# A change to a kernel

A Trainium2 kernel in Tile. Each change is traced through the code before it is run; then its result is given, and at the end why.

## The inputs

From the reference program:

~~~python
D_MODEL = 1024
BATCH = 1
SEQ = 256
DEPTH = 2
D_MIX = D_MODEL
HEAD_DIM = 64
A_HEADS = 4
A_WIDTH = A_HEADS * HEAD_DIM
A_CHUNK = 128
B_HEADS = 8
B_DK = 64
B_DV = 64
B_WIDTH = B_HEADS * B_DV
B_CONV = 4
B_CHUNK = 64
C_HEADS = 4
C_DK = 32
C_DV = 64
C_KEY = C_HEADS * C_DK
C_WIDTH = C_HEADS * C_DV
C_RANK = 16
C_TAU = 16.0
C_CHUNK = 64
D_FF = 2816
ALPHA = (2.0 * DEPTH) ** 0.25
BETA_INIT = (8.0 * DEPTH) ** -0.25
EPS = 1e-5
SPLITS = (A_WIDTH, A_WIDTH,
          3 * B_WIDTH, B_WIDTH, B_HEADS, B_HEADS,
          C_KEY, C_KEY, C_WIDTH, C_WIDTH, C_RANK)
D_IN = sum(SPLITS)
DEPTH_2 = 1
MIX_WIDTH = D_MODEL
A_WIDTH_2 = MIX_WIDTH // 2
B_WIDTH_2 = MIX_WIDTH - A_WIDTH_2
A_HEADS_2 = A_WIDTH_2 // HEAD_DIM
B_HEADS_2 = B_WIDTH_2 // (2 * HEAD_DIM)
DIL_PATTERNS = ((128, 1), (512, 4), (2048, 16))
BAND_BLOCK = 128
Q_BLOCK = 128
N_EXPERTS = 32
TOP_K = 4
D_FF_2 = D_MODEL
SWIGLU_LIMIT = 7.0
SWIGLU_ALPHA = 1.702
MOE_BLOCK = 128
RMS_EPS = 1e-6
def setup_inputs(seed=0):
    out = dict(first_inputs(seed))
    for name, value in second_inputs(seed + 1).items():
        if name != "x":
            out[name + "_2"] = value
    return out
def setup_inputs(seed=0):
    import zlib
    import numpy as np
    out = dict(_drawn_inputs(seed))
    spreads = {}
    factors = {'sgu_ln_g': 5.6,
     'sgu_ln_b': 8.0,
     'gla_gate_up': 2.705,
     'gla_gate_b': 5.015,
     'gla_norm_g': 2.787,
     'norm1_g_2': 3.433,
     'a_q_norm_g_2': 8.0,
     'a_k_norm_g_2': 8.0,
     'b_q_norm_g_2': 6.852,
     'b_k_norm_g_2': 6.672,
     'lambda_q1_2': 62.232,
     'lambda_k1_2': 200.0,
     'lambda_q2_2': 3.185,
     'diff_norm_g_2': 4.298,
     'b_router_2': 17.279,
     'b_gate_up_2': 38.856,
     'b_down_2': 48.944,
     'norm2_g_2': 2.814}
    for name, (base, spread) in spreads.items():
        noise = np.random.default_rng([zlib.crc32(name.encode()), seed]).standard_normal(out[name].shape)
        drawn = base * np.exp(spread * noise) if base else spread * noise
        out[name] = jnp.asarray(drawn.astype(out[name].dtype))
    for name, factor in factors.items():
        out[name] = (out[name] * factor).astype(out[name].dtype)
    return out
~~~

## The kernel

This version passes the check below. Parts that the changes do not touch are left out, as marked.

~~~python
import itertools
import math
from contextlib import ExitStack
import concourse.bass as bass
import concourse.tile as tile
from concourse import mybir
from concourse._compat import with_exitstack
F32 = mybir.dt.float32
F32R = mybir.dt.float32r
AF = mybir.ActivationFunctionType
OP = mybir.AluOpType
AX = mybir.AxisListType
PSUM = bass.MemoryType.PSUM
P = 128
D = 1024
KD = D // P
# ... lines 17 to 21 left out
def drain(steps):
    for _ in steps:
# ... lines 24 to 26 left out
class Kernel:
# ... lines 28 to 45 left out
    def n(self, s):
        self.uid += 1
        return f"{s}_{self.uid}"
# ... lines 49 to 52 left out
    def consts(self):
# ... lines 54 to 57 left out
        self.xT = self.xp.tile([P, KD, 2 * T], F32R, tag="xT", name="xT")
# ... lines 59 to 81 left out
        self.after = c.tile([P, P], F32, name="after")
        nc.vector.scalar_tensor_tensor(self.after, io, 0.0, self.same, op0=OP.is_lt, op1=OP.mult)
# ... lines 84 to 125 left out
    def up_block(self, w, ab, h, l):
        nc = self.nc
        for k in range(KD):
            nc.tensor.matmul(w[:, ab], h[:, k], self.xT[:, k], start=(k == 0), stop=False)
            nc.tensor.matmul(w[:, ab, :T], l[:, k], self.xT[:, k, :T], start=False, stop=(k == KD - 1))
    def conv_block(self, w, h, l):
        mm = self.nc.tensor.matmul
        for k in range(KD):
# ... lines 134 to 136 left out
            mm(w, l[:, k], xh, start=False, stop=(k == KD - 1))
    def up_block_t(self, w, ab, h, l, t):
        half = lambda x: x.rearrange("p (s i) -> p s i", s=2)[:, :, t * P : (t + 1) * P]
        for k in range(KD):
            self.nc.tensor.matmul(half(w[:, ab]), h[:, k], half(self.xT[:, k]), start=(k == 0), stop=False)
            self.nc.tensor.matmul(half(w[:, ab]), l[:, k], half(self.xT[:, k]), start=False, stop=(k == KD - 1))
# ... lines 143 to 175 left out
    def to_T(self, src, t, ks=range(KD), psum=None):
# ... lines 177 to 189 left out
    def residual(self, acc, t, scale):
        for q in range(2):
            x = self.xn[t][:, q * 512 : (q + 1) * 512]
            self.nc.vector.scalar_tensor_tensor(acc[q], x, scale, acc[q], op0=OP.mult, op1=OP.add)
    def add_norm(self, pool, t, acc, eps, g, b, y):
        nc = self.nc
        st = pool.tile([P, 2, 6], F32, tag="ln_s", name=self.n("st"), bufs=2)
        for h in range(2):
            nc.vector.bn_stats(st[:, h], acc[h])
# ... lines 199 to 202 left out
        for h, s in enumerate(hs):
            nc.vector.scalar_tensor_tensor(y[:, s], acc[h], mv[:, 0:1], g[:, s], op0=OP.subtract, op1=OP.mult)
# ... lines 205 to 215 left out
    def ffn(self, w1, w3, w2, ln_g, ln_b, defer=2, extra=2, ahead=None, then=None, hook={}, after=None):
# ... lines 217 to 220 left out
        with self.tc.tile_pool(name=self.n("ffn"), bufs=2, reuse_waits="tile") as pool:
            acc = [[self.bank() for _ in range(2)] for _ in range(2)]
# ... lines 223 to 245 left out
            def products(gT, j, t, q, h, l, first, stop):
                gh = gT[:, j, t * P : (t + 1) * P]
                gl = gT[:, j, T + t * P : T + (t + 1) * P]
                mm = lambda g, w, start, stop: nc.tensor.matmul(acc[t][q], g, w[:, 0, q * 512 : (q + 1) * 512], start=start, stop=stop, skip_group_check=True)
# ... lines 250 to 252 left out
            def down(c, gT):
# ... lines 254 to 256 left out
                for j in range(2):
                    h, l = self.split(r[:, j : j + 1], pools=pools if c >= NCH - extra else None)
                    if late:
                        kept.append((gT, j, h, l))
                    for t in range(1 if late else 2):
                        for q in range(2):
                            products(gT, j, t, q, h, l, c == 0 and j == 0, (c in (0, NCH - 1)) and j == 1)
                        if c == 0 and j == 1:
                            self.residual(acc[t], t, 2.0 * ALPHA)
            def norm(t):
                self.add_norm(pool, t, acc[t], 4e-5, g_row, b_row, pool.tile([P, D], F32, tag="ln_y", name=self.n("y"), bufs=1))
            kept, prev = [], None
            for c in range(NCH):
# ... lines 270 to 273 left out
                hook.get(c, lambda: None)()
# ... lines 275 to 303 left out
    def natural(self, srcs, n, parts=None):
        w, hl = self.wide(), list(parts or ())
        def products(ks, t):
            for k in ks:
# ... lines 308 to 312 left out
                self.nc.tensor.matmul(w[:, t, :n], xl, h, start=False, stop=(k == KD - 1))
        if parts:
            for t in range(2):
                products(range(KD), t)
# ... lines 317 to 351 left out
    def mixing(self, l, ahead, after):
        nc, a, tc = self.nc, self.a, self.tc
        cols = lambda c0, c1: a["w_in"][l][:, c0:c1]
        with tc.tile_pool(name=self.n("mix"), bufs=1, reuse_waits="tile") as mp, tc.tile_pool(name=self.n("md"), bufs=1, space=bass.MemoryType.DRAM) as dp:
# ... lines 356 to 377 left out
            next(gla)
            zs = [mp.tile([P, 512], F32, name=f"zs{t}") for t in range(2)]
            sgu = self.sgu(cols)
            def gates():
# ... lines 382 to 385 left out
                yield
            acc = []
            def out(ks):
                acc.extend(self.wide() for _ in range(2))
                for k0 in ks:
                    for t in range(2):
                        self.to_T(self.mix[t], t, range(k0, k0 + 2))
                    yield from self.out_gemm(acc, a["w_out"][l], self.xT, (k0,), k0 == ks[0], False, ALPHA)
            fill = itertools.chain(gla, sgu, gates(), out((0, 6)))
            rest = lambda: next(fill, None)
# ... lines 396 to 406 left out
            def products(ks, t, qs):
                for k in ks:
                    xh, xl = (self.xT[:, k, at + t * P : at + (t + 1) * P] for at in (0, T))
                    for q in qs:
                        h, lo = (x[:, 0, q * 512 : (q + 1) * 512] for x in hl[k - 2])
                        for x, w, stop in ((xh, h, False), (xh, lo, False), (xl, h, k == 5)):
                            nc.tensor.matmul(acc[t][:, q], x, w, start=False, stop=stop, skip_group_check=True)
            def norm(t):
                self.add_norm(mp, t, [acc[t][:, 0], acc[t][:, 1]], 1e-5, g_row, b_row, self.b4("y"))
# ... lines 416 to 437 left out
    def out_gemm(self, acc, w, xT, ks, first, last, scale=None, gain=None):
        nc = self.nc
        for k0 in ks:
# ... lines 441 to 443 left out
            for j in range(2):
# ... lines 445 to 448 left out
                for t in range(2):
                    xh = xT[:, k, t * P : (t + 1) * P]
                    xl = xT[:, k, T + t * P : T + (t + 1) * P]
                    mm = lambda q, x, w, start, stop: nc.tensor.matmul(acc[t][:, q], x, w[:, 0, q * 512 : (q + 1) * 512], start=start, stop=stop, skip_group_check=True)
# ... lines 453 to 456 left out
                    if closed:
                        self.residual([acc[t][:, 0], acc[t][:, 1]], t, scale)
                self.beside()
                yield
# ... lines 461 to 473 left out
    def sgu(self, cols):
# ... lines 475 to 478 left out
        for t in range(2):
# ... lines 480 to 489 left out
            uvs.append(uv)
        yield
        for t in range(2):
# ... lines 493 to 500 left out
            yield
# ... lines 502 to 510 left out
    def gla(self, n1, vr):
# ... lines 512 to 550 left out
        yield
# ... lines 552 to 564 left out
        yield
        S = [None] * 4
        for n in range(3):
            t, c = n // 2, n % 2
            r = slice(c * 64, c * 64 + 64)
            b = self.bank()
            nc.tensor.matmul(b[:, :256], kdec[r, t], vr[t][r, 0:256], start=True, stop=True)
            S[n + 1] = mp.tile([P, 256], F32, tag="gS", name=self.n("gS"), bufs=3)
            nc.vector.tensor_tensor(S[n + 1].rearrange("p (h i) -> p h i", h=4), b[:, :256].rearrange("p (h i) -> p h i", h=4),
                                    hd[:, :, None].to_broadcast([P, 4, 64]), op=OP.mult)
            if n:
                nc.vector.scalar_tensor_tensor(S[n + 1], S[n], eb[:, n * 64 + 63 : n * 64 + 64], S[n + 1], op0=OP.mult, op1=OP.add)
        yield
        for t in range(2):
            b = self.bank()
            for c in range(2):
                n = 2 * t + c
                r = slice(c * 64, c * 64 + 64)
                if n:
                    nc.tensor.matmul(b[r, :256], qd[:, n * 64 : n * 64 + 64], S[n], start=True, stop=False, skip_group_check=True)
                for h in range(4):
                    nc.tensor.matmul(b[r, h * 64 : h * 64 + 64], pT[r, t * 256 + h * 64 : t * 256 + h * 64 + 64], vr[t][r, h * 64 : h * 64 + 64],
                                     start=(n == 0 and h == 0), stop=True, skip_group_check=True)
            o = self.b2("go")[:, :256]
            nc.scalar.activation(o, b[:, :256], AF.Copy)
            self.gate_out(o, vr[t][:, 256:512], 4, self.mix[t][:, 768:1024])
            yield
    def conv(self, cols, b0, eng=None):
        nc, mp = self.nc, self.mp
        cw = lambda k, blk: self.pcol[:, k * 12 + blk : k * 12 + blk + 1]
        eng = eng or nc.vector
        o = self.b4("cv").rearrange("p (b i) -> p b i", b=4)
        for half in range(2):
            blk = b0 + 2 * half
            r = self.piece(cols(512 + blk * P, 512 + (blk + 2) * P).rearrange("(k p) f -> p k f", p=P))
            w = self.wide()
            for j in range(2):
                self.conv_block(w[:, 0, j * T : (j + 1) * T], *self.split(r[:, :, j * P : (j + 1) * P]))
            self.beside()
            pre = self.b2("pre").rearrange("p (b i) -> p b i", b=2)
            nc.scalar.activation(pre, w[:, 0].rearrange("p (b i) -> p b i", b=2), AF.Copy)
            cv = self.b2("cv").rearrange("p (b i) -> p b i", b=2)
            for j in range(2):
                eng.tensor_scalar(cv[:, j], pre[:, j], cw(3, blk + j), None, op0=OP.mult)
                for i in range(3):
                    eng.scalar_tensor_tensor(cv[:, j, 3 - i :], pre[:, j, : T - 3 + i], cw(i, blk + j), cv[:, j, 3 - i :], op0=OP.mult, op1=OP.add)
            nc.scalar.activation(o[:, 2 * half : 2 * half + 2], cv, AF.Silu)
        return o
    def unit(self, x, bias):
        nc = self.nc
        sq = self.b4("sq").rearrange("p (b i) -> p b i", b=4)
        nc.scalar.activation(sq, x, AF.Square)
        rs = self.b4("rs").rearrange("p (b i) -> p b i", b=4)
        for q in range(2):
            b = self.bank()
            for j in range(2):
                nc.tensor.matmul(b[:, j * T : (j + 1) * T], self.same, sq[:, 2 * q + j], start=True, stop=True)
            nc.scalar.activation(rs[:, 2 * q : 2 * q + 2], b.rearrange("p (b i) -> p b i", b=2), AF.Ln, bias=self.e6)
        nc.scalar.activation(rs, rs, AF.Exp, scale=-0.5, bias=bias)
        out = []
        for t in range(2):
            out.append(self.held("KQ", "KQ", 4).rearrange("p (b i) -> p b i", b=4))
            ts = slice(t * P, (t + 1) * P)
            nc.vector.tensor_tensor(out[t], x[:, :, ts], rs[:, :, ts], op=OP.mult)
        return out
    def ada_start(self):
        nc, a, sp = self.nc, self.a, self.modp
        ct = sp.tile([P, P], F32, name="ct")
        nc.gpsimd.memset(ct, 0.0)
        nc.gpsimd.dma_start(ct[0:8, :], a["c_2"].rearrange("o (k p) -> (o k) p", p=P))
        yield
        b = self.wide()[:, 0]
        nc.tensor.transpose(b[:, :P], ct, self.ident)
        sc = sp.tile([P, 8], F32, name="sc")
        nc.scalar.activation(sc, b[:, :8], AF.Silu)
        self.sc, self.mod = sc, []
    def ada(self, r, pool):
        nc, a, sp = self.nc, self.a, self.modp
        if r == 0:
            yield from self.ada_start()
        m = sp.tile([P, 512], F32, name=f"mod{r}")
        br = sp.tile([P, 512], F32, tag="modt", name=f"bada{r}")
# ... lines 647 to 663 stand in the diff
        nc.vector.tensor_tensor(m, w, br, op=OP.add)
        self.mod.append(m)
        yield
    def gain_rows(self, A, name, scratch):
        self.row_into(scratch, self.a[name])
        yield
        self.nc.vector.scalar_tensor_tensor(A, A, 1.0, scratch, op0=OP.add, op1=OP.mult)
        yield
    def mod_out(self):
        self.mods = self.ctx.enter_context(self.tc.tile_pool(name="mods", bufs=1, space=bass.MemoryType.DRAM)).tile([3, 4, 512], F32, name="mods")
        for r, m in enumerate(self.mod):
            for j in range(4):
                self.nc.gpsimd.dma_start(self.mods[r, j : j + 1], m[32 * j : 32 * j + 1, :])
    def mod_row(self, r, ix):
        src = self.mods[ix // 2, 2 * (ix % 2) : 2 * (ix % 2) + 2].rearrange("a f -> (a f)")
        self.nc.gpsimd.dma_start(r, bass.AP(tensor=src.tensor, offset=src.offset, ap=[[0, P], [1, D]]))
        return r
    def second_consts(self, sp):
        nc = self.nc
        I32 = mybir.dt.int32
        self.biasA = sp.tile([P, 8, 384], F32, name="biasA")
        self.biasB = sp.tile([P, 4, 384], F32, name="biasB")
        di, mi = (self.biasB[:, i].bitcast(I32) for i in range(2))
        tmp = self.raw.tile([P, 2048], F32, tag="raw", name=self.n("raw"))
        d, cnt, mf, neg, ln = (tmp[:, i * 384 : (i + 1) * 384] for i in range(5))
        nc.gpsimd.iota(di[:, 0:128], pattern=[[-1, 128]], base=0, channel_multiplier=1)
        nc.gpsimd.iota(di[:, 128:384], pattern=[[-1, 256]], base=128, channel_multiplier=1)
        nc.vector.tensor_copy(d, di)
        nc.vector.tensor_scalar(cnt, d, 128.0, None, op0=OP.is_le)
        for m in (3, 15):
            nc.vector.tensor_scalar(mi, di, m, None, op0=OP.bitwise_and)
            nc.vector.tensor_copy(mf, mi)
            nc.vector.scalar_tensor_tensor(cnt, mf, 0.0, cnt, op0=OP.is_equal, op1=OP.add)
        nc.vector.tensor_scalar(neg, d, 0.0, -1e30, op0=OP.is_lt, op1=OP.mult)
        nc.vector.tensor_scalar(ln, cnt, 1.0, -1e30, op0=OP.is_lt, op1=OP.mult)
        nc.vector.tensor_tensor(ln, ln, neg, op=OP.add)
        for at, val in ((2.0, math.log(2.0)), (3.0, math.log(1.5))):
            nc.vector.tensor_scalar(mf, cnt, at, val, op0=OP.is_ge, op1=OP.mult)
            nc.vector.tensor_tensor(ln, ln, mf, op=OP.add)
        for h in range(8):
            nc.vector.scalar_tensor_tensor(self.biasA[:, h], d, -(2.0 ** -(h + 1)), ln, op0=OP.mult, op1=OP.add)
        for h in range(4):
            nc.vector.scalar_tensor_tensor(self.biasB[:, h], d, -(2.0 ** (-2 * (h + 1))), neg, op0=OP.mult, op1=OP.add)
    def mod_norm(self, t, src, A, B, h, sq, psum=None):
        nc = self.nc
        ss = self.sp.tile([P, 1], F32, tag="mn_s", name=self.n("mn_s"), bufs=2)
        nc.scalar.activation(sq, src, AF.Square, accum_out=ss)
        r = self.rstd(self.sp, ss, 1e-6, scale=1.0 / D)
        hs = [slice(q * 512, (q + 1) * 512) for q in range(2)]
        for s in hs:
            nc.vector.tensor_tensor(h[:, s], src[:, s], A[:, s], op=OP.mult)
        for s in hs:
            nc.vector.scalar_tensor_tensor(h[:, s], h[:, s], r, B[:, s], op0=OP.mult, op1=OP.add)
        self.to_T(h, t, psum=psum)
    def attention_loads(self, ap):
        nc, a = self.nc, self.a
        gt = ap.tile([P, P], F32, name="gt")
        nc.gpsimd.memset(gt, 0.0)
        for i, name in enumerate(("a_q_norm_g_2", "a_k_norm_g_2", "b_q_norm_g_2", "b_k_norm_g_2")):
            for c in range(2):
                nc.gpsimd.dma_start(gt[i : i + 1, c * 64 : c * 64 + 64], a[name])
        lq = ap.tile([P, 4, 64], F32, name="lq")
        for i, name in enumerate(("lambda_q1_2", "lambda_k1_2", "lambda_q2_2", "lambda_k2_2")):
            self.row_into(lq[:, i], a[name][0])
        dg = self.rows(ap, a["diff_norm_g_2"][0], 128, "dg")
        self.att_par = gt, lq, dg
    def route_loads(self, pool, scratch):
        nc, a = self.nc, self.a
        wr = scratch.tile([P, KD, 32], F32, name="wr")
        nc.gpsimd.dma_start(wr, a["w_router_2"][0].rearrange("(k p) e -> p k e", p=P))
        br = self.rows(pool, a["b_router_2"][0], 32, "br")
        w = pool.tile([P, KD, 2, 32], F32R, name="wrs")
        nc.scalar.activation(w[:, :, 0], wr, AF.Copy)
        nc.vector.tensor_tensor(w[:, :, 1], wr, w[:, :, 0].bitcast(F32), op=OP.subtract)
        self.route_par = br, w.rearrange("p k s e -> p k (s e)")
    def attention(self, after_norm, rb, ob, NE, N2, ahead):
        nc, a = self.nc, self.a
        with self.tc.tile_pool(name="att", bufs=1, reuse_waits="tile") as ap:
            gt, lq, dg = self.att_par
            xT2 = ap.tile([P, KD, 2 * T], F32R, name="xT2")
# ... lines 744 to 746 left out
            self.beside = lambda: stages.pop(0)() if stages else None
            self.rows2 = after_norm()
            gain2 = self.gain_rows(self.rows2[0], "norm2_g_2", rb.tile([P, D], F32, tag="sq", name="gain2"))
            next(gain2)
# ... lines 751 to 753 left out
            next(gain2)
# ... lines 755 to 859 left out
            def at(*steps):
                stages.append(lambda: [f(*x) for f, *x in steps])
# ... lines 862 to 881 left out
            acc = [self.wide() for _ in range(2)]
            at((a_scores, 1)), at((a_values, 0)), at((a_scores, 2)), at((a_values, 1), (a_scores, 3))
            at((a_values, 2)), at((a_values, 3))
            drain(self.out_gemm(acc, a["w_out_2"][0], xT2, (4, 6, 0), True, False, 1.0, g1))
            r = self.scaled(self.piece(a["w_out_2"][0][2 * P : 4 * P, :].rearrange("(k p) f -> p k f", p=P)), g1)
            hl = [self.split(r[:, j : j + 1]) for j in range(2)]
            for t in range(2):
                for q in range(2):
                    for k in (2, 3):
                        xh, xl = (xT2[:, k, o + t * P : o + (t + 1) * P] for o in (0, T))
                        h, lo = (x[:, 0, q * 512 : (q + 1) * 512] for x in hl[k - 2])
                        for x, w, stop in ((xh, h, False), (xh, lo, False), (xl, h, k == 3)):
                            nc.tensor.matmul(acc[t][:, q], x, w, start=False, stop=stop, skip_group_check=True)
        return acc
# ... lines 896 to 899 left out
        self.before = c.tile([P, P], F32, name="before")
        nc.vector.tensor_tensor(self.before, self.causal, self.ident, op=OP.subtract)
# ... lines 902 to 905 left out
    def route(self, mp, acc, rb, N2):
# ... lines 907 to 911 left out
        self.xT = mp.tile([P, KD, 2 * T], F32R, name="xT3")
# ... lines 913 to 916 left out
        for t in range(2):
            src = acc[t].rearrange("p a b -> p (a b)")
            self.mod_norm(t, src, *rows, h2[t], rb.tile([P, D], F32, tag="sq", name=self.n("sq")))
            for k in range(KD):
                for i, at in enumerate((0, T)):
                    x = self.xT[:, k, at + t * P : at + (t + 1) * P]
                    nc.tensor.matmul(w[:, t].rearrange("p s e -> p (s e)"), x, wr[:, k], start=(k + i == 0), stop=(k + i == KD))
# ... lines 924 to 970 left out
    def moe_order(self):
        gu, dn = self.a["w_gate_up_2"][0], self.a["w_down_2"][0]
        for e in range(33):
            if e < 32:
                yield from (gu[e][k * P : (k + 1) * P, :].rearrange("(o p) f -> p o f", p=P) for k in range(KD))
            if e:
                yield from (dn[e - 1][q * 256 : (q + 1) * 256, :].rearrange("(k p) f -> p k f", p=P) for q in range(4))
    def moe_slots(self, ne, n2):
        while True:
            for _ in range(ne):
                yield self.rawE.tile([P, 2048], F32, tag="rawE", name=self.n("rawm"))
            x = self.xp.tile([P, 2, 2048], F32, tag="xT", name=self.n("rawm"))
            for i in range(2):
                yield x[:, i]
            for _ in range(4):
                yield self.raw.tile([P, 2048], F32, tag="raw", name=self.n("rawm"))
            for _ in range(n2):
                yield self.raw2.tile([P, 2048], F32, tag="raw2", name=self.n("rawm"))
    def prefetch(self, n, queue=None):
        for _ in range(n):
            src, r = next(self.order), next(self.slots)
            v = r.rearrange("p (k f) -> p k f", k=src.shape[1])
            (queue or self.nc.sync).dma_start(v, src)
            self.ready.append(v)
    def moe_piece(self, src):
# ... lines 996 to 1002 left out
        return self.ready.pop(0)
    def gather(self, place, n):
        nc, mo = self.nc, self.mo2
        XT = mo.tile([P, KD, 4 * 64], F32, tag="XT", name=self.n("XT"), bufs=2)[:, :, : n * 64]
# ... lines 1007 to 1009 left out
        for k0 in range(0, KD, 4):
# ... lines 1011 to 1021 left out
    def gated(self, oh, gate, n):
        G = []
        for t in range(2):
# ... lines 1025 to 1027 left out
            G.append(g)
        return G
    def gate_up(self, src, sel, XT):
        nc, mo = self.nc, self.mo2
        gu = self.wide()
        for k in range(KD):
# ... lines 1034 to 1051 left out
    def down(self, src, sel, act, G, acc, first, last):
# ... lines 1053 to 1074 left out
        for t in range(2):
            for c in range(2):
                r = slice(c * 64, c * 64 + 64)
                nc.tensor.matmul(acc[t][c], GT[r, t * P : (t + 1) * P], y[r, :], start=first, stop=first or last, skip_group_check=True)
        if first:
            for t in range(2):
                self.residual(acc[t], t, 1.0)
    def overflow(self, acc):
        nc, tc, a, mo = self.nc, self.tc, self.a, self.mo2
        most = nc.values_load(self.cnt[0:1, 32:33], min_val=0, max_val=T)
        with tc.If(most > 64):
            with tc.For_i(0, 32, 1) as e:
                have = nc.values_load(self.cnt[0:1, bass.ds(e, 1)], min_val=0, max_val=T)
                def part(r):
                    sel = mo.tile([P, 64], F32, tag="osel", name=self.n("osel"))
                    nc.vector.tensor_copy(sel, self.eye32[:, bass.ds(e, 1)].to_broadcast([P, 64]))
                    pl = mo.tile([P, 2, 1], F32, tag="opl", name=self.n("opl"))
                    gt = mo.tile([P, 2, 1], F32, tag="ogt", name=self.n("ogt"))
                    for t in range(2):
                        nc.vector.tensor_scalar(pl[:, t], self.place[:, t, bass.ds(e, 1)], -64.0 * r, None, op0=OP.add)
                        nc.vector.tensor_copy(gt[:, t], self.gate[:, t, bass.ds(e, 1)])
                    XT, oh = self.gather([pl[:, t] for t in range(2)], 1)
                    G = self.gated(oh, [gt[:, t] for t in range(2)], 1)
                    gu = lambda k: a["w_gate_up_2"][0][bass.ds(e, 1), k * P : (k + 1) * P, :].rearrange("o p f -> p o f")
                    dn = lambda q: a["w_down_2"][0][bass.ds(e, 1), q * 256 : (q + 1) * 256, :].rearrange("o (k p) f -> p (o k) f", p=P)
                    self.down(dn, sel, self.gate_up(gu, sel, XT), [g[:, 0] for g in G], acc, False, True)
                with tc.If(have > 64):
                    part(1)
                with tc.If(have > 128):
                    part(2)
                    part(3)
    def moe_loads(self):
        nc, a = self.nc, self.a
        self.bgu = self.mo.tile([P, 512], F32, name="bgu")
        for j in range(4):
            nc.sync.dma_start(self.bgu[32 * j : 32 * j + 32], a["b_gate_up_2"][0][:, j * 512 : (j + 1) * 512])
        self.bd = self.mo.tile([32, D], F32, name="bd")
        nc.sync.dma_start(self.bd, a["b_down_2"][0])
        self.g2 = self.mo.tile([P, 512], F32, name="g2")
        for c in range(2):
            g = self.mods[2, 2 + c]
            nc.sync.dma_start(self.g2[c * 64 : c * 64 + 64], bass.AP(tensor=g.tensor, offset=g.offset, ap=[[0, 64], [1, 512]]))
    def moe(self):
        nc, a = self.nc, self.a
        sets, prev = {}, None
        listed = lambda i: None
        sel = lambda e: self.eye32[:, e : e + 1].to_broadcast([P, 64])
        for e in range(33):
            if e < 32:
                if e % 4 == 0:
                    of = lambda x: [x[:, t, e : e + 4] for t in range(2)]
                    XT, oh = self.gather(of(self.place), 4)
                    if e == 0:
                        self.gates()
                    sets[e // 4] = XT, self.gated(oh, of(self.gate), 4)
                XT = sets[e // 4][0][:, :, (e % 4) * 64 : (e % 4) * 64 + 64]
                act = self.gate_up(listed, sel(e), XT)
            if e == 1:
                acc = [[self.bank() for _ in range(2)] for _ in range(2)]
            if e:
                G = [g[:, (e - 1) % 4] for g in sets[(e - 1) // 4][1]]
                self.down(listed, sel(e - 1), prev, G, acc, e == 1, e == 32)
            prev = act
        self.overflow(acc)
        for t in range(2):
            o = self.rawE.tile([P, 2048], F32, tag="rawE", name=self.n("out"))
            for c in range(2):
                cs = slice(c * 512, (c + 1) * 512)
                if c:
                    nc.scalar.activation(o[:, cs], acc[t][c], AF.Copy)
                else:
                    nc.vector.tensor_copy(o[:, cs], acc[t][c])
                nc.sync.dma_start(self.out[0, t * P : (t + 1) * P, cs], o[:, cs])
    def run(self):
        tc, nc, a, ctx_E, NE, N2 = self.tc, self.nc, self.a, self.ctx, 2, 8
        self.moe_consts()
        self.load_x()
        ffn = lambda l, i, ln, **k: self.ffn(a[f"ffn{i}_w1"][l], a[f"ffn{i}_w3"][l], a[f"ffn{i}_w2"][l], a[f"ln{ln}_g"][l], a[f"ln{ln}_b"][l], ahead=self.ahead, **k)
        to_ffn = lambda l, i: lambda: self.up_ahead(a[f"ffn{i}_w1"][l], a[f"ffn{i}_w3"][l])
        columns = lambda srcs, n: lambda: [x for q in range(2) for x in self.natural_parts(srcs, n, q)]
# ... lines 1155 to 1161 stand in the diff
                w = a["w_in"][l]
                with_ada(2 * l, ffn, l, 1, 1, loads=lambda: self.mixing_loads(l, pool), after=columns([w[:, 2560:2832], w[:, 3344:3360]], 288))
                self.mixing(l, self.ahead, to_ffn(l, 2))
            if l == 0:
                with_ada(1, ffn, l, 2, 3, after=to_ffn(1, 1))
        self.mod_out()
        self.early.close()
        self.rawE = ctx_E.enter_context(tc.tile_pool(name="rawE", bufs=NE, side="right", reuse_waits="tile"))
        rb = self.dense.enter_context(tc.tile_pool(name="rowp", bufs=1, side="right", reuse_waits="tile"))
        rows = lambda *ixs: [self.mod_row(rb.tile([P, D], F32, tag=f"row{i}", name=f"row{ix}"), ix) for i, ix in enumerate(ixs)]
        rows1 = rows(1, 0)
        h = [rb.tile([P, D], F32, tag=f"h{t}", name=f"h{t}") for t in range(2)]
        scratch = lambda: rb.tile([P, D], F32, tag="sq", name=self.n("sq"))
        with tc.tile_pool(name="bias", bufs=1, side="right", reuse_waits="tile") as bp:
            self.route_loads(rb, bp)
            self.attention_loads(bp)
            gain1 = self.gain_rows(rows1[0], "norm1_g_2", scratch())
            next(gain1)
            ffn(1, 2, 3, defer=2, extra=1, after=columns([a["w_in_2"][0][:, 1536:2048]], 512), then=lambda t: self.mod_norm(t, self.xn[t], *rows1, h[t], scratch()),
                hook={3: lambda: self.second_consts(bp), 5: lambda: next(gain1)})
            acc = self.attention(lambda: rows(4, 3), rb, h, NE, N2, self.ahead)
        self.splits.close()
        with tc.tile_pool(name="mo", bufs=1) as self.mo:
            self.moe_loads()
            with tc.tile_pool(name="raw2", bufs=N2, reuse_waits="tile") as self.raw2:
                with tc.tile_pool(name="route", bufs=1, reuse_waits="tile") as rt:
                    self.route(rt, acc, rb, N2)
                self.dense.close()
                with tc.tile_pool(name="mo2", bufs=1, side="right", reuse_waits="tile") as self.mo2:
                    self.moe()
class Gdn:
    def __init__(self, kernel):
        self.k, self.nc, self.mp, self.dp = kernel, kernel.nc, kernel.mp, kernel.dp
        self.b2, self.b4, self.bank, self.held = kernel.b2, kernel.b4, kernel.bank, kernel.held
    def gates(self, n1, dtb, nega):
        nc, mp, k = self.nc, self.mp, self.k
        xg = mp.tile([P, 2, 16], F32, name="xg")
        nc.vector.tensor_copy(xg[:, :, 0:8], n1[:, :, 0:8])
        nc.vector.tensor_tensor(xg[:, :, 8:16], n1[:, :, 8:16], bc(dtb[:, None, :], [P, 2, 8]), op=OP.add)
        e = mp.tile([P, 2, 16], F32, name="xg_e")
        nc.scalar.activation(e, xg, AF.Abs)
        nc.scalar.activation(e, e, AF.Exp, scale=-1.0)
        nc.scalar.activation(e, e, AF.Ln, bias=1.0)
        lb = mp.tile([P, 2, 8], F32, name="lb")
        nc.vector.scalar_tensor_tensor(lb, xg[:, :, 0:8], 0.0, e[:, :, 0:8], op0=OP.min, op1=OP.subtract)
        beta = mp.tile([P, 2, 8], F32, name="beta")
        nc.scalar.activation(beta, lb, AF.Exp)
        lg = mp.tile([P, 2, 8], F32, name="lg")
        nc.vector.scalar_tensor_tensor(lg, xg[:, :, 8:16], 0.0, e[:, :, 8:16], op0=OP.max, op1=OP.add)
        nc.vector.tensor_tensor(lg, lg, bc(nega[:, None, :], [P, 2, 8]), op=OP.mult)
        b = self.bank()
        bv = b[:, :64].rearrange("p (t c h) -> p t c h", t=2, c=4)
        for t in range(2):
            for c, lhs in enumerate((k.incl, k.after, k.half[:, 0], k.half[:, 1])):
                nc.tensor.matmul(bv[:, t, c], lhs, lg[:, t], start=True, stop=True)
        ea = self.ea = mp.tile([P, 2, 4, 8], F32, name="ea")
        nc.scalar.activation(ea, bv, AF.Exp)
        self.kdf = mp.tile([P, 2, 8], F32, name="kdf")
        nc.vector.tensor_tensor(self.kdf, ea[:, :, 1], beta, op=OP.mult)
        self.Fs, self.Fi = [], []
        for t in range(2):
            R = self.b2("R")
            nc.gpsimd.tensor_tensor(v8(R), bc(k.mi[:, None, :], [P, 8, 64]), bc(lg[:, t, :, None], [P, 8, 64]), op=OP.mult)
            b = self.bank()
            nc.tensor.matmul(b, k.after, R, start=True, stop=True)
            d = v8(self.b2("dec"))
            nc.scalar.activation(d, v8(b), AF.Exp)
            nc.gpsimd.tensor_tensor(d, d, bc(beta[:, t, :, None], [P, 8, 64]), op=OP.mult)
            self.Fs.append(v8(self.held("F", "Fs", 4)))
            self.Fi.append(v8(self.held("F", "Fi", 4)))
            nc.gpsimd.tensor_tensor(self.Fs[t], d, bc(k.ms[:, None, :], [P, 8, 64]), op=OP.mult)
            nc.gpsimd.tensor_tensor(self.Fi[t], d, bc(k.mi[:, None, :], [P, 8, 64]), op=OP.mult)
    def pairs(self, A, B, t, out):
        banks = [self.bank()[:, :256].rearrange("p (a i) -> p a i", a=4) for _ in range(2)]
        for p in range(4):
            for c in range(2):
                for h in range(2):
                    r, cs = slice(h * 64, h * 64 + 64), slice(c * 64, c * 64 + 64)
                    self.nc.tensor.matmul(banks[h][cs, p], A[t][r, p, cs], B[t][r, p, cs], start=True, stop=True)
        for h in range(2):
# ... lines 1242 to 1295 left out
    def natural(self, vT):
        nc, k, ea = self.nc, self.k, self.ea
        self.X, self.kd = [], []
        for t in range(2):
# ... lines 1300 to 1309 left out
            self.X.append(X)
            self.kd.append(kd)
# ... lines 1312 to 1316 left out
    def solve(self, rest):
        nc, X = self.nc, self.X
        NT, z = [], []
        for t in range(2):
# ... lines 1321 to 1324 left out
            NT.append(v8(self.b4("NT")))
# ... lines 1326 to 1330 left out
        for t in range(2):
            z.append(v8(self.b4("z")))
# ... lines 1333 to 1343 left out
        for t in range(2):
# ... lines 1345 to 1348 left out
            self.Ut.append(self.held("KQ", "Ut", 4))
# ... lines 1350 to 1354 left out
            self.WT.append(self.held("F", "WT", 4).rearrange("p (a i) -> p a i", a=4))
# ... lines 1356 to 1411 left out
def kernel(**inputs):
# ... lines 1413 to 1424 left out
    for i, (shape, dtype) in enumerate(_OUTS):
        dt = _mybir.dt.from_np(_np.dtype(dtype))
        outs.append(nc.dram_tensor(f"out_{i}_dram", shape, dt, kind="ExternalOutput").ap())
# ... lines 1428 to 1432 left out
~~~

## The check

Each version is built for the chip and then run in the instruction-level simulator with its race detector on. The run must end, and the outputs must be finite and agree with the reference within bounds. A version can fail by a data race, a semaphore race, a deadlock, NaN or inf, wrong values, a read of memory that it has not written, or a refusal by the build. The simulator fills memory that was never written with NaN and refuses most reads of bytes that still belong to an earlier tile. Tile gives a tile its slot at its first write; tiles of one tag take their slots in the order in which the code first writes them, while other ready work may be reordered; a deadlock over slots is found when the kernel is built. The race detector takes semaphore waits and drains, with what follows from them, as order. Queue order serves between TensorE's matmuls and transposes, except in the row-tile case below; on another engine it does not order a compute instruction's write after an earlier compute instruction's read, whatever the distance. It also counts as data races, when nothing orders them, two engines on one PSUM bank and 32-partition quadrant, reads included; two matmuls from different row tiles of one tiling mode into one bank and quadrant; and two Pool instructions in which different Q7 cores both read or both write the same 16 partitions, the cores being counted from each operand's start partition. A wait on an engine's compute instruction covers its earlier compute instructions. Most reads of SBUF or PSUM bytes last written under another tensor's name are refused, padding included.

## Change 1, to the kernel above

~~~diff
--- before.py
+++ after.py
@@ -647,17 +647,25 @@
         src = a["b_ada_2"]
         nc.gpsimd.dma_start(br, bass.AP(tensor=src.tensor, offset=src.offset + r * 2048, ap=[[512, 4], [0, 32], [1, 512]]))
         acc = pool.tile([P, 4, 512], F32, tag="ada", name=self.n("ada"))
-        for k in range(KD):
+        def load(k):
             for hf in range(2):
-                v = pool.tile([P, 2, 512], F32, tag="adaw", name=self.n("adaw"), bufs=3)
+                v = pool.tile([P, 2, 512], F32, tag="adaw", name=self.n("adaw"), bufs=4)
                 c0 = r * 2048 + hf * 1024
                 nc.sync.dma_start(v, a["w_ada_2"][0][k * P : (k + 1) * P, c0 : c0 + 1024].rearrange("p (j f) -> p j f", j=2))
-                o = acc[:, 2 * hf : 2 * hf + 2]
-                nc.gpsimd.tensor_scalar(v if k else o, v, self.sc[:, k : k + 1], None, op0=OP.mult)
+                pieces.append(v)
+        pieces = []
+        load(0)
+        yield
+        for k in range(KD):
+            if k < KD - 1:
+                load(k + 1)
+            for hf in range(2):
+                v, o = pieces.pop(0), acc[:, 2 * hf : 2 * hf + 2]
                 if k:
-                    nc.gpsimd.tensor_tensor(o, o, v, op=OP.add)
-            if k:
-                yield
+                    nc.vector.scalar_tensor_tensor(o, v, self.sc[:, k : k + 1], o, op0=OP.mult, op1=OP.add)
+                else:
+                    nc.vector.tensor_scalar(o, v, self.sc[:, 0:1], None, op0=OP.mult)
+            yield
         w = self.wide()[:, 0]
         for j in range(4):
             nc.tensor.matmul(w[32 * j : 32 * j + 32, :], self.ones[:, :32], acc[:, j], start=True, stop=True, tile_position=(0, 32 * j))
@@ -1155,7 +1163,7 @@
         def with_ada(r, f, *x, loads=lambda: None, **k):
             with tc.tile_pool(name=self.n("ada"), bufs=1, reuse_waits="tile") as pool:
                 steps = self.ada(r, pool)
-                f(*x, hook={1: loads, **{c: lambda: next(steps, None) for c in range(2, 12)}}, **k)
+                f(*x, hook={c: lambda c=c: (next(steps, None), c == 1 and loads()) for c in range(11)}, **k)
         self.ahead = None
         for l in range(2):
             with tc.tile_pool(name=self.n("par"), bufs=1) as pool:
~~~

### Trace

1. The diff in order.
 - `for k` becomes `def load(k)`: `adaw` goes from `bufs=3` to `bufs=4`, and the `nc.sync` DMA now appends `v` to `pieces`.
 - New `pieces = []`, `load(0)`, `yield`: one extra generator step.
 - New compute loop: load `k + 1` ahead, pop two pieces, accumulate into `acc[:, 2 * hf : 2 * hf + 2]`. Pool's `tensor_scalar` and `tensor_tensor` become VectorE's `scalar_tensor_tensor`, or `tensor_scalar` at k = 0.
 - The `yield` is now unconditional in k.
 - `with_ada`: the hook map goes from {1: loads, 2..11: next} to {0..10: next, with loads after the step at c = 1}.

2. The number of hook calls against the number of generator steps: is the final part, `self.mod.append(m)`, always reached? `down` handles 256 rows per chunk (two `j` of 128), and D_FF = 2816 = 11 x 256, so `for c in range(NCH)` runs c = 0..10. `hook.get(c, lambda: None)()` therefore fires 11 times.
 - Old code, r = 0: one yield in `ada_start`, seven for k = 1..7, one at the end, 9 in all. Hooks at c = 2..10 are 9 calls, which agrees with the passing code.
 - New code, r = 0: one in `ada_start`, one after `load(0)`, eight for k = 0..7, one at the end, 11 in all. Calls at c = 0..10 are 11.
 - The eleventh call resumes after k = 7's yield and runs the four matmuls, the add into `m` and the append. It just fits.
 - r = 1 and r = 2 need 10, so the append comes at c = 9 and the c = 10 call returns the `None` default.
 - `self.mod` receives three entries before `mod_out` walks them.

3. The late-binding question in the dictionary of lambdas: `lambda c=c:` fixes c per entry. `c == 1 and loads()` runs `loads` once, at c = 1 as before, only now after a generator step. For r = 1 the default `loads` returns None. `steps` is the generator of that call of `with_ada`. The comprehension is consistent.

4. Names inside the generator. `load` refers to `pieces`, which is assigned after the `def` but before `load(0)`, so the closure is filled. `pool`, `a`, `nc` and `r` are locals of `ada`. `load` contains no `yield`, so it is an ordinary function and its body executes on the call.

5. The `adaw` slots, run by hand with four of 4 KiB.
 - `load(0)`: v0 and v1 take slots 0 and 1; `pieces` holds 2.
 - k = 0: `load(1)` takes slots 2 and 3; `pieces` holds 4; v0 and v1 are popped and read into `acc`.
 - k = 1: `load(2)` needs slots 0 and 1, whose last readers are k = 0's two VectorE instructions, already written in program order. v2 and v3 are then popped.
 - k = 4: `load(5)` takes slots 2 and 3, freed by k = 3's reads; v8 and v9 are popped from slots 0 and 1.
 - k = 6: `load(7)` takes the slots of pieces 10 and 11, read at k = 5.
 - k = 7: the guard `if k < KD - 1` loads nothing, and the last two are popped; `pieces` ends empty.
 Never more than four are live, and every slot needed is freed by an earlier instruction. Four slots suffice for this order.

6. Could the sync queue close a cycle? `load(2)` waits on k = 0's VectorE work, which waits on `load(0)`'s DMAs and on `self.sc`. For r = 0, `self.sc` waits on the transpose and the Silu at c = 1. All those are written earlier than `load(2)`, which comes at c = 3. FFN piece loads behind it on the queue are later in program order. Each wait points backwards.

7. Values. Old: `o = v0*sc0`, then `v = v*sc[k]`, `o += v`. New: `(v * sc[k]) + o`, the same sum over eight k. `pieces.pop(0)` is first in, first out, and `load` appends hf = 0 before hf = 1, so hf = 0 meets `acc[:, 0:2]` and hf = 1 meets `acc[:, 2:4]`. `c0 = r * 2048 + hf * 1024` is unchanged. At k = 0 `sc[:, 0:1]` is the same column. All of `acc` is written at k = 0 before k = 1 reads it, so no unwritten bytes are read.

8. Operand legality on VectorE. `v` and each `o` are [P, 2, 512] F32 in SBUF from partition 0; the scalar is [P, 1] in SBUF. The Trainium skill's VectorE page gives a hang only where two SBUF tensor inputs start in different quadrants; `v` and `o` both start in quadrant 0, and so does `sc`. Output and `in1` are the same access pattern, element on element, and two-tensor operations take no 2-port mode, so the overlap hazard of a split stream does not arise.

9. Races.
 - Successive VectorE instructions on one `o` form a read-after-write. The skill warns that the pipeline drain does not cover this; Tile tracks it through tile accesses and emits the waits.
 - DMA over a slot last read by VectorE is ordered by the slot release.
 - The matmul reads `acc[:, j]` after a VectorE producer instead of Pool; that is also a tracked dependency.
 - `v` is no longer written by compute at all, which removes one write.
 - The removed Pool pair takes no hand-written wait with it.

10. PSUM. `ada` uses `self.wide()` twice.
 - The final one falls at c = 10 for r = 0 and c = 9 for r = 1, 2. In the old code it was c = 10 (ninth call from 2) and c = 9 (eighth call from 2), so those are unchanged.
 - The one in `ada_start` moves from c = 3 to c = 1, for r = 0 only. Could it meet two wides held across the first chunks? It holds its slot only from the transpose to the Silu that reads `b[:, :8]`, both independent of the chunk's own wide. The loop's own allocation lines and the `wide` tag's count are left out, so the alignment with the first chunk is not visible. The four `acc` tiles come from `bank`, not from `wide`.

11. Earlier starts at c = 0. For r = 0, `ct` gets Pool's memset over all [P, P], then the DMA of 8 rows; the transpose at c = 1 reads `ct` and `self.ident`, fully written. For r = 1, 2, `m`, `br` and `acc` come at c = 0; `br` reuses tag `modt`, whose previous reader is the earlier round's add into `m`, already written. `self.sc` persists in `modp`. The line that creates `modp` is left out; `ada` already used it inside the same `ffn` call two chunks later.

12. Space. The `ada` pool goes from 8 + 12 = 20 KiB to 8 + 16 = 24 KiB per partition while the FFN pool is open. The rest of that moment's pools are left out, so no total can be formed. Growth is 4 KiB against the 208 KiB or so that the skill gives as usable. This remains a residual risk.

13. Weighing. The tightest point is the step count, 11 calls for 11 steps at r = 0; it closes with NCH = 11 and the final append at c = 10. The riskiest new access is the reload of an `adaw` slot by `load(k + 1)` while pieces of k are pending; `bufs=4` with two pops per step closes it. What stays open is unseen: 4 KiB of space and the early `wide` at c = 1. The forecast is that the version passes.

Verdict before the run: it passes the check (chance of passing: 80 in 100).

### Result

The version passed the check.

## Why change 1 passed

A near version produced NaN or inf:

~~~text
NonfiniteError: mods_8698 has 131072 nan elements, 100%
~~~

From that version to this one:

~~~diff
--- before.py
+++ after.py
@@ -1164,5 +1164,5 @@
             with tc.tile_pool(name=self.n("ada"), bufs=1, reuse_waits="tile") as pool:
                 steps = self.ada(r, pool)
-                f(*x, hook={c: lambda c=c: (next(steps, None), c == 1 and loads()) for c in range(1, 12)}, **k)
+                f(*x, hook={c: lambda c=c: (next(steps, None), c == 1 and loads()) for c in range(11)}, **k)
         self.ahead = None
         for l in range(2):
~~~

The place where the change could most easily break is the count of generator steps against hook calls. With the added `yield` after `load(0)` and the unconditional `yield`, `ada` needs 1 + 1 + 8 + 1 = 11 `next` calls at r = 0 and 10 at r = 1 and 2. The last call runs the matmuls, the add into `m` and `self.mod.append(m)`. D_FF = 2816 in chunks of 256 gives c = 0..10, so `for c in range(11)` supplies exactly 11.

In the near version `range(1, 12)` supplies only c = 1..10, because the key 11 is never looked up. Round 0 stops after k = 7 and never appends; rounds 1 and 2 finish exactly. `self.mod` then holds two entries, so `mod_out` writes `mods[0]` and `mods[1]` and leaves `mods[2]` unwritten.

The message's 131072 elements equal 128 x 1024, the broadcast read in `mod_row`, and 100% fits a read wholly inside `mods[2]`, likely `rows(4, 3)` with ix = 4. Rounds 1 and 2 would also sit one place too low. The rule comes from the code, and from the check's NaN fill: a generator's tail runs only if it is resumed often enough.

On a chip. No chip run of this version is shown, and a pass in the simulator leaves that open.

The trace in hindsight. The forecast was right. Step 2 decided it: 11 calls for 11 steps at r = 0, with the append at c = 10, exactly the margin that the near version loses. Step 2 takes the chunk count from `for j in range(2)` and D_FF, since the line setting NCH is left out. Steps 10 to 12 left the early `wide`, the line creating `modp` and 4 KiB of space open because their lines are left out; the pass settles all three for this check.

To carry over. When a change adds or removes a `yield` in a generator that hooks advance, recount the calls that really fire, per round, against the steps up to the final append; a call too few drops the tail silently.
